# A change to a kernel

A Trainium2 kernel in Tile for eight cores. Each change is traced through the code before it is run; then its result is given, and at the end why.

## The inputs

From the reference program:

~~~python
D_MODEL = 2048
BATCH = 1
SEQ = 512
DEPTH = 2
N_MIXERS = 2
N_SSD_LAYERS = (DEPTH + 1) // 2
N_SB_LAYERS = DEPTH // 2
PLE_DIM = 256
SSD_EXPAND = 2
SSD_D_INNER = SSD_EXPAND * D_MODEL
SSD_HEAD_DIM = 64
SSD_N_HEADS = SSD_D_INNER // SSD_HEAD_DIM
SSD_N_GROUPS = 8
SSD_HEADS_PER_GROUP = SSD_N_HEADS // SSD_N_GROUPS
SSD_D_STATE = 128
SSD_D_CONV = 4
SSD_CHUNK = 128
SSD_CONV_DIM = SSD_D_INNER + 2 * SSD_N_GROUPS * SSD_D_STATE
SSD_IN_DIM = SSD_D_INNER + SSD_CONV_DIM + SSD_N_HEADS
SB_HEAD_DIM = 128
SB_N_HEADS = D_MODEL // SB_HEAD_DIM
SB_WIDTH = SB_N_HEADS * SB_HEAD_DIM
SB_QBLOCK = 128
NORM_EPS = 1e-6
GATED_NORM_EPS = 1e-5
kernel_name = "ssd_stickbreaking_interleaved_ple"
_drawn_inputs = setup_float32
def setup_float32(seed: int = 0) -> dict:
    key = jax.random.key(0)
    ks = jax.random.split(key, 24)
    f32 = jnp.float32
    nrm = lambda k, shape, sc: jax.random.normal(k, shape, f32) * sc
    dt0 = jnp.exp(jax.random.uniform(ks[7], (N_SSD_LAYERS, SSD_N_HEADS), f32)
                  * (math.log(0.1) - math.log(0.001)) + math.log(0.001))
    return {
        "x": nrm(ks[0], (BATCH, SEQ, D_MODEL), 1.0),
        "p": nrm(ks[1], (DEPTH, BATCH, SEQ, PLE_DIM), 1.0),
        "norm_w": 1.0 + nrm(ks[2], (DEPTH, D_MODEL), 0.02),
        "ssd_in_w": nrm(ks[3], (N_SSD_LAYERS, D_MODEL, SSD_IN_DIM), D_MODEL ** -0.5),
        "ssd_conv_w": nrm(ks[4], (N_SSD_LAYERS, SSD_D_CONV, SSD_CONV_DIM), SSD_D_CONV ** -0.5),
        "ssd_conv_b": nrm(ks[5], (N_SSD_LAYERS, SSD_CONV_DIM), 0.02),
        "ssd_dt_bias": dt0 + jnp.log(-jnp.expm1(-dt0)),
        "ssd_a_log": jnp.log(jax.random.uniform(ks[8], (N_SSD_LAYERS, SSD_N_HEADS), f32, 1.0, 16.0)),
        "ssd_d": 1.0 + nrm(ks[9], (N_SSD_LAYERS, SSD_N_HEADS), 0.02),
        "ssd_gnorm_w": 1.0 + nrm(ks[10], (N_SSD_LAYERS, SSD_D_INNER), 0.02),
        "ssd_out_w": nrm(ks[11], (N_SSD_LAYERS, SSD_D_INNER, D_MODEL), SSD_D_INNER ** -0.5),
        "sb_in_w": nrm(ks[12], (N_SB_LAYERS, D_MODEL, 4 * SB_WIDTH), D_MODEL ** -0.5),
        "sb_qn_w": 1.0 + nrm(ks[13], (N_SB_LAYERS, SB_HEAD_DIM), 0.02),
        "sb_kn_w": 1.0 + nrm(ks[14], (N_SB_LAYERS, SB_HEAD_DIM), 0.02),
        "sb_out_w": nrm(ks[15], (N_SB_LAYERS, SB_WIDTH, D_MODEL), SB_WIDTH ** -0.5),
        "ple_norm_w": 1.0 + nrm(ks[16], (DEPTH, D_MODEL), 0.02),
        "ple_gate_w": nrm(ks[17], (DEPTH, D_MODEL, D_MODEL), D_MODEL ** -0.5),
        "ple_proj_w": nrm(ks[18], (DEPTH, PLE_DIM, D_MODEL), 0.5 * PLE_DIM ** -0.5),
    }
def setup_float32(seed=0):
    import zlib
    import numpy as np
    out = dict(_drawn_inputs(seed))
    spreads = {}
    factors = {'ssd_conv_b': 2.789,
     'ssd_d': 5.352,
     'ssd_gnorm_w': 4.082,
     'sb_qn_w': 8.0,
     'sb_kn_w': 8.0,
     'ple_norm_w': 8.0}
    for name, (base, spread) in spreads.items():
        noise = np.random.default_rng([zlib.crc32(name.encode()), seed]).standard_normal(out[name].shape)
        drawn = base * np.exp(spread * noise) if base else spread * noise
        out[name] = __import__('jax').numpy.asarray(drawn.astype(out[name].dtype))
    for name, factor in factors.items():
        out[name] = (out[name] * factor).astype(out[name].dtype)
    return out
def setup_inputs():
    return {k: jnp.asarray(v).astype(jnp.bfloat16) for k, v in setup_float32(0).items()}
~~~

## The kernel

This version passes the check below.

~~~python
from concourse import bass, mybir
from concourse.masks import make_identity
BF = mybir.dt.bfloat16
F32 = mybir.dt.float32
ACT = mybir.ActivationFunctionType
ALU = mybir.AluOpType
GROUPS = [list(range(8))]
NCH = 4
L = 128
D = 2048
KT = 16
EPS = 1e-6
GEPS = 1e-5
def input_shard_spec():
    ax = ("core_a", "core_b", "hbm")
    return {
        "x": (None, None, ax),
        "norm_w": (None, ax),
        "ssd_dt_bias": (None, ax),
        "ssd_a_log": (None, ax),
        "ssd_d": (None, ax),
        "ssd_gnorm_w": (None, ax),
        "ssd_out_w": (None, None, ax),
        "sb_out_w": (None, None, ax),
        "ple_norm_w": (None, ax),
        "ple_gate_w": (None, None, ax),
        "ple_proj_w": (None, None, ax),
    }
def bc_in(ap, n):
    p, m = ap.shape
    return ap.unsqueeze(2).to_broadcast([p, m, n])
def bc_mid(ap, n):
    p, m = ap.shape
    return ap.unsqueeze(1).to_broadcast([p, n, m])
def kernel(tc, ins, outs):
    nc = tc.nc
    ins = {k: v[tuple(slice(None) for _ in v.shape)] for k, v in ins.items()}
    V, S, P, T, SP = nc.vector, nc.scalar, nc.gpsimd, nc.tensor, nc.sync
    pid_sp = nc.sync.partition_id()
    pid_ac = nc.scalar.partition_id()
    x = ins["x"][0]
    in_w = ins["ssd_in_w"][0]
    sb_w = ins["sb_in_w"][0]
    out = outs[0][0]
    P0_cm = tc.tile_pool(name="keep", bufs=1)
    P0 = P0_cm.__enter__()
    work_cm = tc.tile_pool(name="work", bufs=2)
    work = work_cm.__enter__()
    ps_mm_cm = tc.tile_pool(name="psmm", bufs=4, space=bass.MemoryType.PSUM)
    ps_mm = ps_mm_cm.__enter__()
    ps_tp_cm = tc.tile_pool(name="pstp", bufs=2, space=bass.MemoryType.PSUM)
    ps_tp = ps_tp_cm.__enter__()
    ps_sm_cm = tc.tile_pool(name="pssm", bufs=2, space=bass.MemoryType.PSUM)
    ps_sm = ps_sm_cm.__enter__()
    def mm(shape):
        return ps_mm.tile(shape, F32, name="mm", tag="mm")
    def tpp(shape):
        return ps_tp.tile(shape, BF, name="tp", tag="tp")
    def smp(shape):
        return ps_sm.tile(shape, F32, name="sm", tag="sm")
    def f520(nm):
        return work.tile([128, 520], F32, name=nm, tag="f520", bufs=5)
    def b512(nm):
        return work.tile([128, 512], BF, name=nm, tag="b512", bufs=8)
    def f256(nm):
        return work.tile([128, 256], F32, name=nm, tag="f256", bufs=4)
    def b256(nm):
        return work.tile([128, 256], BF, name=nm, tag="b256", bufs=5)
    def heads(ap):
        return ap.rearrange("p (h d) -> p h d", h=8)
    ygat = [P0.tile([128, 8, 4, L], BF, name=f"ygat{c}") for c in range(NCH)]
    agp = [P0.tile([128, 2, 8, 129], F32, name=f"agp{i}") for i in range(2)]
    agat = [agp[c // 2][:, c % 2] for c in range(NCH)]
    bgat = [P0.tile([128, 8, 129], F32, name=f"bgat{c}")[:] for c in range(NCH)]
    ogat = [ygat[c][:, :, 0:2, :] for c in range(NCH)]
    W_out = P0.tile([128, 32, 256], BF, name="W_out")
    W_pr = P0.tile([128, 4, 256], BF, name="W_pr")
    W_g0 = P0.tile([128, KT, 256], BF, name="W_g0")
    W_x = P0.tile([128, KT, 512], BF, name="W_x")
    W_bc = P0.tile([128, 2, KT, 128], BF, name="W_bc")
    W_z = P0.tile([128, KT, 512], BF, name="W_z")
    W_dt = P0.tile([128, KT, 8], BF, name="W_dt")
    W_vg = W_x
    W_qk = [P0.tile([128, 8, 512], BF, name="W_qk0")[:], W_bc[:].rearrange("p a k c -> p (a k c)").rearrange("p (k c) -> p k c", c=512)]
    wz = W_z[:].rearrange("p k c -> p (k c)").rearrange("p (a k c) -> p a k c", a=2, c=256)
    W_so, W_g1 = wz[:, 0], wz[:, 1]
    h = P0.tile([128, NCH, 256], F32, name="h")
    p_sb = h[:].bitcast(BF).rearrange("p c (l f) -> p (c l) f", l=2)
    xs = P0.tile([128, NCH, 256], BF, name="xs")
    pph = P0.tile([128, 2 * NCH, 256], BF, name="pph")
    ident = P0.tile([128, 128], BF, name="ident")
    one_bf = P0.tile([1, 128], BF, name="one_bf")
    qk_w = P0.tile([128, 1], F32, name="qk_w")
    U_bf = P0.tile([128, 128], BF, name="U_bf")
    SL_bf = P0.tile([128, 128], BF, name="SL_bf")
    mats = P0.tile([128, 3, 128], F32, name="mats")
    nhalf = P0.tile([128, 8], F32, name="nhalf")
    halfc = P0.tile([128, 1], F32, name="halfc")
    cols = P0.tile([128, 64], F32, name="cols")
    rows24 = P0.tile([128, 24], F32, name="rows24")
    diagD = P0.tile([128, 4, 128], BF, name="diagD")
    rb = P0.tile([128, 512], F32, name="rb")
    xpre = P0.tile([128, 6, 259], BF, name="xpre")
    dec = [P0.tile([128, 8, 128], BF, name=f"dec{c}") for c in range(NCH)]
    stf = P0.tile([128, 512], F32, name="stf")
    stage = P0.tile([40, 128], BF, name="stage")
    nstage = P0.tile([4, 128], BF, name="nstage")
    srow = P0.tile([1, 24], BF, name="srow")
    dt = P0.tile([128, NCH * 8], F32, name="dt")
    adt = P0.tile([128, NCH * 8], F32, name="adt")
    ex = P0.tile([128, 3, NCH * 8], F32, name="ex")
    dv = P0.tile([128, 4, NCH * 8], F32, name="dv")
    ea = P0.tile([128, 8], F32, name="ea")
    kT = P0.tile([128, 2, 512], BF, name="kT")
    vv = P0.tile([128, NCH, 256], BF, name="vv")
    order_cm = tc.manual_schedule()
    order_cm.__enter__()
    sbv = sb_w.rearrange("(k p) (j c) -> p k j c", p=128, j=4)
    cw, cb = ins["ssd_conv_w"][0], ins["ssd_conv_b"]
    NW0, NW1, PN, GN, CW, CB, QN = 0, 2, 4, 8, 12, 36, 42
    def row(c0, n):
        return stage[c0 - 4:c0 - 4 + n, :]
    def load_x(q):
        return SP.dma_start(
            out=W_x[:, :, q * 256:(q + 1) * 256],
            in_=in_w[:, bass.ds(pid_sp * 512 + 4096 + q * 256, 256)].rearrange("(k p) c -> p k c", p=128),
        )
    SP.dma_start(out=xs[:], in_=x.rearrange("(c p) f -> p c f", p=128))
    S.dma_start(out=nstage[:], in_=ins["norm_w"].rearrange("l (k p) -> (l k) p", p=128))
    P.dma_start(out=srow[:, 0:8], in_=ins["ssd_dt_bias"])
    P.dma_start(out=srow[:, 8:16], in_=ins["ssd_a_log"])
    P.dma_start(out=srow[:, 16:24], in_=ins["ssd_d"])
    SP.dma_start(out=row(PN, 4), in_=ins["ple_norm_w"].rearrange("l (k p) -> (l k) p", p=128))
    SP.dma_start(out=row(GN, 4), in_=ins["ssd_gnorm_w"][0].rearrange("(k p) -> k p", p=128))
    for t in range(4):
        S.dma_start(out=row(CW + 4 * t, 4), in_=cw[t, bass.ds(pid_ac * 512, 512)].rearrange("(k p) -> k p", p=128))
    S.dma_start(out=row(CW + 16, 4), in_=cw[:, bass.ds(pid_ac * 128 + 4096, 128)])
    S.dma_start(out=row(CW + 20, 4), in_=cw[:, bass.ds(pid_ac * 128 + 5120, 128)])
    SP.dma_start(out=row(QN, 1), in_=ins["sb_qn_w"])
    SP.dma_start(out=row(QN + 1, 1), in_=ins["sb_kn_w"])
    SP.dma_start(out=row(CB, 4), in_=cb[0, bass.ds(pid_sp * 512, 512)].rearrange("(k p) -> k p", p=128))
    SP.dma_start(out=row(CB + 4, 1), in_=cb[:, bass.ds(pid_sp * 128 + 4096, 128)])
    SP.dma_start(out=row(CB + 5, 1), in_=cb[:, bass.ds(pid_sp * 128 + 5120, 128)])
    load_x(0)
    def load_rest(after):
        d = SP.dma_start(out=W_dt[:], in_=in_w[:, bass.ds(pid_sp * 8 + 10240, 8)].rearrange("(k p) c -> p k c", p=128))
        tc.add_manual_dep(d.ins, after.ins.name, mybir.DependencyInfo(mybir.DependencyClass.Sync, mybir.DependencyReason.DATA), reason="the gathers go first")
        load_x(1)
        for i in range(2):
            SP.dma_start(out=W_bc[:, i], in_=in_w[:, bass.ds(pid_sp * 128 + 8192 + 1024 * i, 128)].rearrange("(k p) c -> p k c", p=128))
        for q in range(2):
            SP.dma_start(
                out=W_z[:, q * 8:(q + 1) * 8, :],
                in_=in_w[q * 1024:(q + 1) * 1024, bass.ds(pid_sp * 512, 512)].rearrange("(k p) c -> p k c", p=128),
            )
        for q in range(4):
            SP.dma_start(
                out=W_out[:, q * 8:(q + 1) * 8, :],
                in_=ins["ssd_out_w"][0, q * 1024:(q + 1) * 1024, :].rearrange("(k p) c -> p k c", p=128),
            )
        SP.dma_start(out=W_pr[:], in_=ins["ple_proj_w"].rearrange("l (k p) c -> p (l k) c", p=128))
        SP.dma_start(out=p_sb, in_=ins["p"].rearrange("l b (c q) f -> q (l b c) f", q=128))
        for q in range(2):
            SP.dma_start(out=W_g0[:, q * 8:(q + 1) * 8, :], in_=ins["ple_gate_w"][0, q * 1024:(q + 1) * 1024, :].rearrange("(k p) c -> p k c", p=128))
        for j in range(2):
            SP.dma_start(out=W_qk[0][:, :, j * 256:(j + 1) * 256], in_=sbv[:, 0:8, j, bass.ds(pid_sp * 256, 256)])
    def load_vg():
        for j in range(2):
            SP.dma_start(out=W_vg[:, :, j * 256:(j + 1) * 256], in_=sbv[:, :, 2 + j, bass.ds(pid_sp * 256, 256)])
    def load_k():
        for j in range(2):
            SP.dma_start(out=W_qk[1][:, :, j * 256:(j + 1) * 256], in_=sbv[:, 8:16, j, bass.ds(pid_sp * 256, 256)])
    def load_tail():
        for q in range(2):
            SP.dma_start(out=W_so[:, q * 8:(q + 1) * 8, :], in_=ins["sb_out_w"][0, q * 1024:(q + 1) * 1024, :].rearrange("(k p) c -> p k c", p=128))
        for q in range(2):
            SP.dma_start(out=W_g1[:, q * 8:(q + 1) * 8, :], in_=ins["ple_gate_w"][1, q * 1024:(q + 1) * 1024, :].rearrange("(k p) c -> p k c", p=128))
    make_identity(nc, ident[:])
    V.memset(nhalf[:], -0.5)
    V.memset(halfc[:], 0.5)
    V.memset(mats[:], 1.0)
    V.memset(one_bf[:], 1.0)
    P.affine_select(out=mats[:, 0, :], in_=mats[:, 0, :], pattern=[[1, 128]], compare_op=ALU.is_ge, fill=0.0, base=0, channel_multiplier=-1)
    P.affine_select(out=mats[:, 1, :], in_=mats[:, 1, :], pattern=[[-1, 128]], compare_op=ALU.is_gt, fill=0.0, base=0, channel_multiplier=1)
    tps = tpp([128, 4])
    T.transpose(tps[:], nstage[:], ident[0:4, 0:4])
    V.tensor_copy(cols[:, 0:4], tps[:])
    def tapcol(t, j):
        i = CW + (4 * t + j if j < 4 else 16 + 4 * (j - 4) + t)
        return cols[:, i:i + 1]
    cc_cm = tc.collective(
        replica_groups=GROUPS,
        shared_outs=[t[:] for t in (*ygat, *agp)] + bgat,
        sems=7 * NCH,
    )
    cc = cc_cm.__enter__()
    sems = iter(cc.sems)
    def bcast(dst, src, pat):
        sem = next(sems)
        inc = cc.remote_dma_broadcast_einops(dst, src, remote_sem=sem, repeat=pat)
        cc.wait_inc(sem, inc, acquire=[dst])
    def rstd_of(dst, src, n, scale, eps):
        m = work.tile([128, 8], F32, name="rst", tag="rst", bufs=4)
        V.tensor_scalar(m[:, 0:n], src, scale, eps, op0=ALU.mult, op1=ALU.add)
        P.tensor_tensor(out=dst, in0=m[:, 0:n], in1=nhalf[:, 0:n], op=ALU.pow)
    def send_pay(src, sq, wcol):
        pay = work.tile([128, 129], F32, name="pay", tag="pay", bufs=4)
        junk = b256("junk")
        pt = tpp([128, 2, 128])
        for j in range(2):
            T.transpose(pt[:, j, :], src[:, j * 128:(j + 1) * 128], ident[:])
        S.activation(junk[:], sq, ACT.Square, accum_out=pay[:, 128:129])
        last = V.tensor_tensor(pay[:, 0:128].bitcast(BF).rearrange("p (j t) -> p j t", j=2), pt[:], bc_in(cols[:, wcol:wcol + 2], 128), op=ALU.mult)
        return pay, last
    def send(src, sq, wcol, gat):
        pay, last = send_pay(src, sq, wcol)
        bcast(gat, pay[:], "R p f -> S p R f")
        return last
    def recv_rstd(c, gat, scale, eps, nm):
        ssum = work.tile([128, 1], F32, name="ssum", tag="ssum")
        V.tensor_reduce(ssum[:], gat[c][:, :, 128:129].rearrange("p r o -> p (r o)"), axis=mybir.AxisListType.X, op=ALU.add)
        r = work.tile([128, 1], F32, name=nm, tag=nm, bufs=4)
        rstd_of(r[:], ssum[:], 1, scale, eps)
        return r
    def hview(gat, c, kk):
        return gat[c][:, kk // 2, (kk % 2) * 64:(kk % 2) * 64 + 64].bitcast(BF)
    for c in range(NCH):
        last = send(xs[:, c, :], xs[:, c, :], NW0, agat[c])
    load_rest(last)
    V.tensor_copy(U_bf[:], mats[:, 0, :])
    V.tensor_copy(SL_bf[:], mats[:, 1, :])
    V.memset(xpre[:, :, 0:3], 0.0)
    tps = tpp([128, 40])
    T.transpose(tps[:], stage[:], ident[0:40, 0:40])
    V.tensor_copy(cols[:, 4:44], tps[:])
    V.tensor_scalar(qk_w[:], cols[:, QN:QN + 1], cols[:, QN + 1:QN + 2], 128.0 ** -0.5, op0=ALU.mult, op1=ALU.mult)
    rps = smp([128, 24])
    T.matmul(rps[:], lhsT=one_bf[:], rhs=srow[:], start=True, stop=True)
    V.tensor_copy(rows24[:], rps[:])
    for j in range(4):
        P.tensor_tensor(out=diagD[:, j, :].rearrange("p (a d) -> p a d", a=2), in0=ident[:].rearrange("p (a d) -> p a d", a=2), in1=bc_in(rows24[:, 16 + 2 * j:18 + 2 * j], 64), op=ALU.mult)
    rx = []
    def norm_rows(c):
        r = recv_rstd(c, agat, 1.0 / D, EPS, "rx")
        rx.append(r)
        dg = work.tile([128, 129], F32, name="dg", tag="pay", bufs=4)
        V.tensor_scalar(dg[:, 0:128], ident[:], r[:], None, op0=ALU.mult)
        ps = smp([128, 128])
        T.matmul(ps[:], lhsT=mats[:, 2, :], rhs=dg[:, 0:128], start=True, stop=True)
        S.activation(rb[:, c * L:(c + 1) * L], ps[:], ACT.Copy)
    def decays():
        dtp = smp([128, NCH, 8])
        for c in range(NCH):
            for k in range(KT):
                T.matmul(dtp[:, c, :], lhsT=hview(agat, c, k), rhs=W_dt[:, k, :], start=(k == 0), stop=(k == KT - 1))
            V.scalar_tensor_tensor(dv[:, 0, c * 8:(c + 1) * 8], dtp[:, c, :], rx[c][:], rows24[:, 0:8], op0=ALU.mult, op1=ALU.add)
        S.activation(dv[:, 1, :], dv[:, 0, :], ACT.Abs)
        S.activation(dv[:, 2, :], dv[:, 1, :], ACT.Exp, scale=-1.0)
        S.activation(dv[:, 3, :], dv[:, 2, :], ACT.Ln, bias=1.0)
        S.activation(ea[:], rows24[:, 8:16], ACT.Exp)
        V.scalar_tensor_tensor(dt[:], dv[:, 0, :], 0.0, dv[:, 3, :], op0=ALU.max, op1=ALU.add)
        V.scalar_tensor_tensor(adt[:].rearrange("p (c h) -> p c h", c=NCH), dt[:].rearrange("p (c h) -> p c h", c=NCH), -1.0, bc_mid(ea[:], NCH), op0=ALU.mult, op1=ALU.mult)
    def decay_cols():
        exs = smp([128, 3, NCH * 8])
        for i in range(3):
            T.matmul(exs[:, i, :], lhsT=mats[:, i, :], rhs=adt[:], start=True, stop=True)
        S.activation(ex[:], exs[:], ACT.Exp)
    def decay_mat(c):
        rh = f520("rh")[:].bitcast(BF)[:, 0:1024]
        rh3 = heads(rh)
        (V if c % 2 else P).tensor_tensor(out=rh3, in0=bc_mid(U_bf[:], 8), in1=bc_in(adt[:, c * 8:(c + 1) * 8], 128), op=ALU.mult)
        for q in range(2):
            sg = smp([128, 4, 128])
            T.matmul(sg[:], lhsT=SL_bf[:], rhs=rh3[:, q * 4:(q + 1) * 4, :], start=True, stop=True)
            S.activation(dec[c][:, q * 4:(q + 1) * 4, :], sg[:], ACT.Exp)
    xbc = {}
    zs = {}
    accs = {}
    def xproj(hf, j):
        t0 = hf * 256
        if hf not in xbc:
            xbc[hf] = work.tile([128, 6, 256], BF, name="xbc", tag="xbc", bufs=2)
        ps = mm([128, 256])
        for k in range(KT):
            w = W_x[:, k, j * 128:(j + 1) * 128] if j < 4 else W_bc[:, j - 4, k, :]
            T.matmul(ps[:], lhsT=w, rhs=agp[hf][:, :, k // 2, (k % 2) * 64:(k % 2) * 64 + 64].bitcast(BF), start=(k == 0), stop=(k == KT - 1))
        if hf == 1:
            V.tensor_copy(xpre[:, j, 0:3], xpre[:, j, 256:259])
        V.tensor_tensor(xpre[:, j, 3:259], ps[:], rb[:, t0:t0 + 256], op=ALU.mult)
        acc = f256("acc")
        S.activation(acc[:], xpre[:, j, 3:259], ACT.Identity, scale=tapcol(3, j), bias=cols[:, CB + j:CB + j + 1])
        for t in range(3):
            V.scalar_tensor_tensor(acc[:], xpre[:, j, t:t + 256], tapcol(t, j), acc[:], op0=ALU.mult, op1=ALU.add)
        accs[hf, j] = acc
    def silu(hf, j):
        S.activation(xbc[hf][:, j, :], accs[hf, j][:], ACT.Silu)
    def zproj(c):
        ps = mm([128, 512])
        for k in range(KT):
            T.matmul(ps[:], lhsT=hview(agat, c, k), rhs=W_z[:, k, :], start=(k == 0), stop=(k == KT - 1))
        z = b512("z")
        S.activation(z[:], ps[:], ACT.Silu, scale=rx[c][:])
        zs[c] = z
    def embed(lc):
        pp_ = tpp([128, 2, 128])
        for j in range(2):
            T.transpose(pp_[:, j, :], p_sb[:, lc, j * 128:(j + 1) * 128], ident[:])
        pT = b256("pT")
        S.activation(pT[:].rearrange("p (j t) -> p j t", j=2), pp_[:], ACT.Copy)
        yield
        ps = smp([128, 256])
        for j in range(2):
            T.matmul(ps[:], lhsT=pT[:, j * 128:(j + 1) * 128], rhs=W_pr[:, (lc // NCH) * 2 + j, :], start=(j == 0), stop=(j == 1))
        S.activation(pph[:, lc, :], ps[:], ACT.Copy, scale=0.5)
        yield
    stb = {}
    def scan_chunk(c):
        hf, o = c // 2, (c % 2) * 128
        xb = xbc[hf]
        dt_c = dt[:, c * 8:(c + 1) * 8]
        sp = smp([128, 128])
        T.matmul(sp[:], lhsT=xb[:, 4, o:o + 128], rhs=xb[:, 5, o:o + 128], start=True, stop=True)
        pt = tpp([128, 5, 128])
        for j in range(5):
            T.transpose(pt[:, j, :], xb[:, j, o:o + 128], ident[:])
        scm = b256("scm")
        V.tensor_tensor(scm[:, 0:128], sp[:], U_bf[:], op=ALU.mult)
        M = dec[c]
        V.tensor_tensor(M[:], dec[c][:], bc_mid(scm[:, 0:128], 8), op=ALU.mult)
        xdt = b512("xdt")
        V.tensor_tensor(heads(xdt[:]), pt[:, 0:4, :].rearrange("p j (a d) -> p (j a) d", a=2), bc_in(dt_c, 64), op=ALU.mult)
        if c < NCH - 1:
            Bt = b256("Bt")
            S.activation(Bt[:, 0:128], pt[:, 4, :], ACT.Copy)
            xde = b512("xde")
            P.tensor_tensor(out=heads(xde[:]), in0=heads(xdt[:]), in1=bc_in(ex[:, 1, c * 8:(c + 1) * 8], 64), op=ALU.mult)
        yield
        yd = mm([128, 512])
        for j in range(4):
            T.matmul(yd[:, j * 128:(j + 1) * 128], lhsT=xb[:, j, o:o + 128], rhs=diagD[:, j, :], start=(j == 0), stop=False, skip_group_check=True)
        for hh in range(8):
            T.matmul(yd[:, hh * 64:(hh + 1) * 64], lhsT=M[:, hh, :], rhs=xdt[:, hh * 64:(hh + 1) * 64], start=False, stop=(hh == 7), skip_group_check=True)
        y = b512("y")
        if c > 0:
            yo = mm([128, 512])
            T.matmul(yo[:], lhsT=xb[:, 5, o:o + 128], rhs=stb[c][:], start=True, stop=True)
            t1 = f520("t1")[:, 0:512]
            V.tensor_tensor(heads(t1), heads(yo[:]), bc_in(ex[:, 0, c * 8:(c + 1) * 8], 64), op=ALU.mult)
            V.tensor_tensor(t1, t1, yd[:], op=ALU.add)
            V.tensor_tensor(y[:], t1, zs[c][:], op=ALU.mult)
        else:
            V.tensor_tensor(y[:], yd[:], zs[c][:], op=ALU.mult)
        yn = b512("yn")
        gss = work.tile([128, 1], F32, name="gss", tag="gss")
        S.activation(yn[:], y[:], ACT.Square, accum_out=gss[:])
        rg = work.tile([128, 1], F32, name="rg", tag="rg")
        rstd_of(rg[:], gss[:], 1, 1.0 / 512, GEPS)
        V.tensor_scalar(yn[:], y[:], rg[:], None, op0=ALU.mult)
        yield
        if c < NCH - 1:
            if c > 0:
                P.tensor_tensor(out=heads(stf[:]), in0=heads(stf[:]), in1=bc_in(ex[:, 2, c * 8:(c + 1) * 8], 64), op=ALU.mult)
            cs = mm([128, 512])
            T.matmul(cs[:], lhsT=Bt[:, 0:128], rhs=xde[:], start=True, stop=True)
            nb = b512("stb")
            if c == 0:
                S.activation(nb[:], cs[:], ACT.Copy)
                V.tensor_copy(stf[:], cs[:])
            else:
                V.tensor_tensor(stf[:], stf[:], cs[:], op=ALU.add)
                S.activation(nb[:], stf[:], ACT.Copy)
            stb[c + 1] = nb
        yield
        pt2 = tpp([128, 4, 128])
        for j in range(4):
            T.transpose(pt2[:, j, :], yn[:, j * 128:(j + 1) * 128], ident[:])
        yp = b512("yp")[:].rearrange("p (j t) -> p j t", j=4)
        V.tensor_tensor(yp, pt2[:], bc_in(cols[:, GN:GN + 4], 128), op=ALU.mult)
        bcast(ygat[c][:], yp, "R p b t -> S p R b t")
        yield
    def send_h(c, wcol, gat):
        hb = b256("hb")
        V.tensor_copy(hb[:], h[:, c, :])
        yield
        send(hb[:], h[:, c, :], wcol, gat[c])
        yield
    def out_proj0(c):
        ps = mm([128, 256])
        for kk in range(32):
            T.matmul(ps[:], lhsT=ygat[c][:, kk // 4, kk % 4, :], rhs=W_out[:, kk, :], start=(kk == 0), stop=(kk == 31))
        V.tensor_tensor(h[:, c, :], ps[:], xs[:, c, :], op=ALU.add)
        yield from send_h(c, PN, agat)
    def gate(c, layer, W_g):
        rh = recv_rstd(c, agat, 4.0 / D, 4.0 * EPS, "rgate")
        ps = mm([128, 256])
        for kk in range(KT):
            T.matmul(ps[:], lhsT=hview(agat, c, kk), rhs=W_g[:, kk, :], start=(kk == 0), stop=(kk == KT - 1))
        th = f256("th")
        S.activation(th[:], ps[:], ACT.Tanh, scale=rh[:])
        V.scalar_tensor_tensor(th[:], th[:], 1.0, pph[:, layer * NCH + c, :], op0=ALU.add, op1=ALU.mult)
        return th
    def gate0(c):
        th = gate(c, 0, W_g0)
        V.tensor_tensor(h[:, c, :], h[:, c, :], th[:], op=ALU.add)
        yield from send_h(c, NW1, bgat)
    qTs, gsl = {}, {}
    def in_proj1(c):
        r = recv_rstd(c, bgat, 1.0 / D, EPS, "rsb")
        qk = mm([128, 512])
        for kk in range(KT):
            T.matmul(qk[:], lhsT=hview(bgat, c, kk), rhs=W_qk[kk // 8][:, kk % 8, :], start=(kk == 0), stop=(kk == KT - 1))
        ss4 = work.tile([128, 4], F32, name="ss4", tag="ss4")
        junk = b512("junk5")
        for i in range(4):
            S.activation(junk[:, i * 128:(i + 1) * 128], qk[:, i * 128:(i + 1) * 128], ACT.Square, scale=r[:], accum_out=ss4[:, i:i + 1])
        r4 = work.tile([128, 4], F32, name="r4", tag="r4")
        rstd_of(r4[:], ss4[:], 4, 1.0 / 128, EPS)
        V.tensor_scalar(r4[:], r4[:], r[:], None, op0=ALU.mult)
        qkn = b512("qkn")
        V.tensor_tensor(qkn[:].rearrange("p (i d) -> p i d", i=4), qk[:].rearrange("p (i d) -> p i d", i=4), bc_in(r4[:], 128), op=ALU.mult)
        yield
        vg = mm([128, 512])
        for kk in range(KT):
            T.matmul(vg[:], lhsT=hview(bgat, c, kk), rhs=W_vg[:, kk, :], start=(kk == 0), stop=(kk == KT - 1))
        S.activation(vv[:, c, :], vg[:, 0:256], ACT.Copy, scale=r[:])
        gs = f256("gs")
        S.activation(gs[:], vg[:, 256:512], ACT.Silu, scale=r[:])
        gsl[c] = gs
        yield
        pt = tpp([128, 4, 128])
        for i in range(4):
            T.transpose(pt[:, i, :], qkn[:, i * 128:(i + 1) * 128], ident[:])
        qT = b256("qT")
        V.tensor_scalar(qT[:].rearrange("p (i t) -> p i t", i=2), pt[:, 0:2, :], qk_w[:], None, op0=ALU.mult)
        V.tensor_copy(kT[:, :, c * L:(c + 1) * L], pt[:, 2:4, :])
        qTs[c] = qT
        yield
    def attend(c):
        Wd = (c + 1) * L
        po = smp([128, 256])
        atts = []
        for hd in range(2):
            sc = mm([128, 512])
            T.matmul(sc[:, 0:Wd], lhsT=qTs[c][:, hd * 128:(hd + 1) * 128], rhs=kT[:, hd, 0:Wd], start=True, stop=True)
            th = f520("ath")
            S.activation(th[:, 0:Wd], sc[:, 0:Wd], ACT.Tanh, scale=0.5)
            P.affine_select(out=th[:, Wd - 128:Wd], in_=th[:, Wd - 128:Wd], pattern=[[-1, 128]], compare_op=ALU.is_gt, fill=-1.0, base=0, channel_multiplier=1)
            om = f520("om")
            V.tensor_scalar(om[:, 0:Wd], th[:, 0:Wd], -1.0, 1.0, op0=ALU.mult, op1=ALU.add)
            V.memset(om[:, Wd:Wd + 1], 1.0)
            V.tensor_tensor_scan(om[:, 0:Wd][:, ::-1], om[:, 0:Wd][:, ::-1], halfc[:].to_broadcast([128, Wd]), 1.0, op0=ALU.mult, op1=ALU.mult)
            att = b512("att")
            V.scalar_tensor_tensor(att[:, 0:Wd], th[:, 0:Wd], 1.0, om[:, 1:Wd + 1], op0=ALU.add, op1=ALU.mult)
            atts.append(att)
        yield
        aTs = []
        for hd in range(2):
            pt = tpp([128, 4, 128])
            for b in range(c + 1):
                T.transpose(pt[:, b, :], atts[hd][:, b * 128:(b + 1) * 128], ident[:])
            aT = b512("aT")[:].rearrange("p (b t) -> p b t", b=4)
            S.activation(aT[:, 0:c + 1, :], pt[:, 0:c + 1, :], ACT.Copy, scale=0.5)
            aTs.append(aT)
            yield
        for hd in range(2):
            for b in range(c + 1):
                T.matmul(po[:, hd * 128:(hd + 1) * 128], lhsT=aTs[hd][:, b, :], rhs=vv[:, b, hd * 128:(hd + 1) * 128], start=(b == 0), stop=(b == c))
        og = b256("og")
        V.tensor_tensor(og[:], po[:], gsl[c][:], op=ALU.mult)
        yield
        pt = tpp([128, 2, 128])
        for j in range(2):
            T.transpose(pt[:, j, :], og[:, j * 128:(j + 1) * 128], ident[:])
        op_ = b256("opay")[:].rearrange("p (j t) -> p j t", j=2)
        V.tensor_copy(op_, pt[:])
        bcast(ogat[c], op_, "R p b t -> S p R b t")
        yield
    def out_proj1(c):
        ps = mm([128, 256])
        for kk in range(KT):
            T.matmul(ps[:], lhsT=ogat[c][:, kk // 2, kk % 2, :], rhs=W_so[:, kk, :], start=(kk == 0), stop=(kk == KT - 1))
        V.tensor_tensor(h[:, c, :], h[:, c, :], ps[:], op=ALU.add)
        yield from send_h(c, PN + 2, agat)
    def gate1(c):
        th = gate(c, 1, W_g1)
        fp = work.tile([128, 129], F32, name="fp", tag="pay", bufs=4)[:, 0:128]
        V.tensor_tensor(fp.bitcast(BF), h[:, c, :], th[:], op=ALU.add)
        dst = bgat[c][:, :, 0:128]
        bcast(dst, fp, "R p f -> S p R f")
        SP.dma_start(out=out[c * L:(c + 1) * L, :].rearrange("p (r f) -> p r f", r=8), in_=dst.bitcast(BF))
        yield
    def xz(hf, j):
        xproj(hf, j)
        silu(hf, j)
    sc = [None] * NCH
    o0, g0, i1, at, o1, g1 = ([f(c) for c in range(NCH)] for f in (out_proj0, gate0, in_proj1, attend, out_proj1, gate1))
    em = [embed(lc) for lc in range(2 * NCH)]
    def start_scan(c):
        sc[c] = scan_chunk(c)
        next(sc[c])
    norm_rows(0)
    norm_rows(1)
    xproj(0, 0)
    xproj(0, 1)
    norm_rows(2)
    norm_rows(3)
    decays()
    xproj(0, 2)
    decay_cols()
    decay_mat(0)
    decay_mat(1)
    xproj(0, 3)
    decay_mat(2)
    decay_mat(3)
    for j in range(4):
        silu(0, j)
    xz(0, 4)
    xz(0, 5)
    zproj(0)
    start_scan(0)
    start_scan(1)
    zproj(1)
    next(sc[0])
    next(sc[0])
    xz(1, 0)
    next(sc[1])
    next(sc[1])
    xz(1, 1)
    next(sc[0])
    xz(1, 2)
    next(sc[1])
    xz(1, 3)
    load_vg()
    xz(1, 4)
    xz(1, 5)
    load_k()
    for lc in range(2 * NCH):
        next(em[lc])
        if lc:
            next(em[lc - 1])
    next(em[7])
    next(o0[0])
    zproj(2)
    next(o0[0])
    start_scan(2)
    start_scan(3)
    next(o0[1])
    next(sc[2])
    next(sc[2])
    next(o0[1])
    zproj(3)
    load_tail()
    next(g0[0])
    next(sc[3])
    next(sc[3])
    next(sc[2])
    next(g0[0])
    next(g0[1])
    next(sc[3])
    next(g0[1])
    next(i1[0])
    next(i1[0])
    next(o0[2])
    next(i1[0])
    next(o0[2])
    next(at[0])
    next(o0[3])
    next(o0[3])
    next(i1[1])
    next(at[0])
    next(at[0])
    next(g0[2])
    next(at[0])
    next(i1[1])
    next(at[0])
    next(g0[2])
    next(g0[3])
    next(i1[1])
    next(g0[3])
    next(i1[2])
    next(at[1])
    next(i1[2])
    next(at[1])
    next(at[1])
    next(i1[3])
    next(at[1])
    next(i1[2])
    next(at[1])
    next(at[2])
    next(i1[3])
    next(i1[3])
    next(at[3])
    next(o1[0])
    next(o1[0])
    next(at[2])
    next(at[2])
    next(o1[1])
    next(at[2])
    next(o1[1])
    next(at[3])
    next(at[3])
    next(at[2])
    next(at[3])
    next(g1[0])
    next(at[3])
    next(g1[1])
    next(o1[2])
    next(o1[2])
    next(o1[3])
    next(o1[3])
    next(g1[2])
    next(g1[3])
    order_cm.__exit__(None, None, None)
    cc_cm.__exit__(None, None, None)
    for cm in (ps_sm_cm, ps_tp_cm, ps_mm_cm, work_cm, P0_cm):
        cm.__exit__(None, None, None)
~~~

## The check

Each version is built for the chip and then run in the instruction-level simulator with its race detector on. The run must end, and the outputs must be finite and agree with the reference within bounds. A version can fail by a data race, a semaphore race, a deadlock, NaN or inf, wrong values, a read of memory that it has not written, or a refusal by the build. The simulator fills memory that was never written with NaN and refuses most reads of bytes that still belong to an earlier tile. Tile gives a tile its slot at its first write; tiles of one tag take their slots in the order in which the code first writes them, while other ready work may be reordered; a deadlock over slots is found when the kernel is built.

## Change 1, to the kernel above

~~~diff
--- before.py
+++ after.py
@@ -63,7 +63,7 @@
     def b512(nm):
         return work.tile([128, 512], BF, name=nm, tag="b512", bufs=8)
     def f256(nm):
-        return work.tile([128, 256], F32, name=nm, tag="f256", bufs=4)
+        return work.tile([128, 256], F32, name=nm, tag="f256", bufs=6)
     def b256(nm):
         return work.tile([128, 256], BF, name=nm, tag="b256", bufs=5)
     def heads(ap):
@@ -95,6 +95,7 @@
     SL_bf = P0.tile([128, 128], BF, name="SL_bf")
     mats = P0.tile([128, 3, 128], F32, name="mats")
     nhalf = P0.tile([128, 8], F32, name="nhalf")
+    pad = P0.tile([128, 1], F32, name="pad")
     halfc = P0.tile([128, 1], F32, name="halfc")
     cols = P0.tile([128, 64], F32, name="cols")
     rows24 = P0.tile([128, 24], F32, name="rows24")
@@ -130,6 +131,8 @@
     P.dma_start(out=srow[:, 0:8], in_=ins["ssd_dt_bias"])
     P.dma_start(out=srow[:, 8:16], in_=ins["ssd_a_log"])
     P.dma_start(out=srow[:, 16:24], in_=ins["ssd_d"])
+    load_x(0)
+    SP.dma_start(out=W_dt[:], in_=in_w[:, bass.ds(pid_sp * 8 + 10240, 8)].rearrange("(k p) c -> p k c", p=128))
     SP.dma_start(out=row(PN, 4), in_=ins["ple_norm_w"].rearrange("l (k p) -> (l k) p", p=128))
     SP.dma_start(out=row(GN, 4), in_=ins["ssd_gnorm_w"][0].rearrange("(k p) -> k p", p=128))
     for t in range(4):
@@ -141,11 +144,9 @@
     SP.dma_start(out=row(CB, 4), in_=cb[0, bass.ds(pid_sp * 512, 512)].rearrange("(k p) -> k p", p=128))
     SP.dma_start(out=row(CB + 4, 1), in_=cb[:, bass.ds(pid_sp * 128 + 4096, 128)])
     SP.dma_start(out=row(CB + 5, 1), in_=cb[:, bass.ds(pid_sp * 128 + 5120, 128)])
-    load_x(0)
     def load_rest(after):
-        d = SP.dma_start(out=W_dt[:], in_=in_w[:, bass.ds(pid_sp * 8 + 10240, 8)].rearrange("(k p) c -> p k c", p=128))
+        d = load_x(1)
         tc.add_manual_dep(d.ins, after.ins.name, mybir.DependencyInfo(mybir.DependencyClass.Sync, mybir.DependencyReason.DATA), reason="the gathers go first")
-        load_x(1)
         for i in range(2):
             SP.dma_start(out=W_bc[:, i], in_=in_w[:, bass.ds(pid_sp * 128 + 8192 + 1024 * i, 128)].rearrange("(k p) c -> p k c", p=128))
         for q in range(2):
@@ -203,19 +204,17 @@
         m = work.tile([128, 8], F32, name="rst", tag="rst", bufs=4)
         V.tensor_scalar(m[:, 0:n], src, scale, eps, op0=ALU.mult, op1=ALU.add)
         P.tensor_tensor(out=dst, in0=m[:, 0:n], in1=nhalf[:, 0:n], op=ALU.pow)
-    def send_pay(src, sq, wcol):
+    def send_sq(sq):
         pay = work.tile([128, 129], F32, name="pay", tag="pay", bufs=4)
         junk = b256("junk")
+        S.activation(junk[:], sq, ACT.Square, accum_out=pay[:, 128:129])
+        return pay
+    def send_rows(pay, src, wcol, gat):
         pt = tpp([128, 2, 128])
         for j in range(2):
             T.transpose(pt[:, j, :], src[:, j * 128:(j + 1) * 128], ident[:])
-        S.activation(junk[:], sq, ACT.Square, accum_out=pay[:, 128:129])
-        last = V.tensor_tensor(pay[:, 0:128].bitcast(BF).rearrange("p (j t) -> p j t", j=2), pt[:], bc_in(cols[:, wcol:wcol + 2], 128), op=ALU.mult)
-        return pay, last
-    def send(src, sq, wcol, gat):
-        pay, last = send_pay(src, sq, wcol)
+        V.tensor_tensor(pay[:, 0:128].bitcast(BF).rearrange("p (j t) -> p j t", j=2), pt[:], bc_in(cols[:, wcol:wcol + 2], 128), op=ALU.mult)
         bcast(gat, pay[:], "R p f -> S p R f")
-        return last
     def recv_rstd(c, gat, scale, eps, nm):
         ssum = work.tile([128, 1], F32, name="ssum", tag="ssum")
         V.tensor_reduce(ssum[:], gat[c][:, :, 128:129].rearrange("p r o -> p (r o)"), axis=mybir.AxisListType.X, op=ALU.add)
@@ -225,20 +224,21 @@
     def hview(gat, c, kk):
         return gat[c][:, kk // 2, (kk % 2) * 64:(kk % 2) * 64 + 64].bitcast(BF)
     for c in range(NCH):
-        last = send(xs[:, c, :], xs[:, c, :], NW0, agat[c])
-    load_rest(last)
-    V.tensor_copy(U_bf[:], mats[:, 0, :])
-    V.tensor_copy(SL_bf[:], mats[:, 1, :])
-    V.memset(xpre[:, :, 0:3], 0.0)
-    tps = tpp([128, 40])
-    T.transpose(tps[:], stage[:], ident[0:40, 0:40])
-    V.tensor_copy(cols[:, 4:44], tps[:])
-    V.tensor_scalar(qk_w[:], cols[:, QN:QN + 1], cols[:, QN + 1:QN + 2], 128.0 ** -0.5, op0=ALU.mult, op1=ALU.mult)
-    rps = smp([128, 24])
-    T.matmul(rps[:], lhsT=one_bf[:], rhs=srow[:], start=True, stop=True)
-    V.tensor_copy(rows24[:], rps[:])
-    for j in range(4):
-        P.tensor_tensor(out=diagD[:, j, :].rearrange("p (a d) -> p a d", a=2), in0=ident[:].rearrange("p (a d) -> p a d", a=2), in1=bc_in(rows24[:, 16 + 2 * j:18 + 2 * j], 64), op=ALU.mult)
+        send_rows(send_sq(xs[:, c, :]), xs[:, c, :], NW0, agat[c])
+    load_rest(P.memset(pad[:], 0.0))
+    def setup_cols():
+        V.tensor_copy(U_bf[:], mats[:, 0, :])
+        V.tensor_copy(SL_bf[:], mats[:, 1, :])
+        V.memset(xpre[:, :, 0:3], 0.0)
+        tps = tpp([128, 40])
+        T.transpose(tps[:], stage[:], ident[0:40, 0:40])
+        V.tensor_copy(cols[:, 4:44], tps[:])
+        V.tensor_scalar(qk_w[:], cols[:, QN:QN + 1], cols[:, QN + 1:QN + 2], 128.0 ** -0.5, op0=ALU.mult, op1=ALU.mult)
+        rps = smp([128, 24])
+        T.matmul(rps[:], lhsT=one_bf[:], rhs=srow[:], start=True, stop=True)
+        V.tensor_copy(rows24[:], rps[:])
+        for j in range(4):
+            P.tensor_tensor(out=diagD[:, j, :].rearrange("p (a d) -> p a d", a=2), in0=ident[:].rearrange("p (a d) -> p a d", a=2), in1=bc_in(rows24[:, 16 + 2 * j:18 + 2 * j], 64), op=ALU.mult)
     rx = []
     def norm_rows(c):
         r = recv_rstd(c, agat, 1.0 / D, EPS, "rx")
@@ -268,7 +268,7 @@
     def decay_mat(c):
         rh = f520("rh")[:].bitcast(BF)[:, 0:1024]
         rh3 = heads(rh)
-        (V if c % 2 else P).tensor_tensor(out=rh3, in0=bc_mid(U_bf[:], 8), in1=bc_in(adt[:, c * 8:(c + 1) * 8], 128), op=ALU.mult)
+        P.tensor_tensor(out=rh3, in0=bc_mid(U_bf[:], 8), in1=bc_in(adt[:, c * 8:(c + 1) * 8], 128), op=ALU.mult)
         for q in range(2):
             sg = smp([128, 4, 128])
             T.matmul(sg[:], lhsT=SL_bf[:], rhs=rh3[:, q * 4:(q + 1) * 4, :], start=True, stop=True)
@@ -284,6 +284,10 @@
         for k in range(KT):
             w = W_x[:, k, j * 128:(j + 1) * 128] if j < 4 else W_bc[:, j - 4, k, :]
             T.matmul(ps[:], lhsT=w, rhs=agp[hf][:, :, k // 2, (k % 2) * 64:(k % 2) * 64 + 64].bitcast(BF), start=(k == 0), stop=(k == KT - 1))
+        accs[hf, j] = ps
+    def conv(hf, j):
+        t0 = hf * 256
+        ps = accs[hf, j]
         if hf == 1:
             V.tensor_copy(xpre[:, j, 0:3], xpre[:, j, 256:259])
         V.tensor_tensor(xpre[:, j, 3:259], ps[:], rb[:, t0:t0 + 256], op=ALU.mult)
@@ -353,9 +357,6 @@
         yn = b512("yn")
         gss = work.tile([128, 1], F32, name="gss", tag="gss")
         S.activation(yn[:], y[:], ACT.Square, accum_out=gss[:])
-        rg = work.tile([128, 1], F32, name="rg", tag="rg")
-        rstd_of(rg[:], gss[:], 1, 1.0 / 512, GEPS)
-        V.tensor_scalar(yn[:], y[:], rg[:], None, op0=ALU.mult)
         yield
         if c < NCH - 1:
             if c > 0:
@@ -371,6 +372,11 @@
                 S.activation(nb[:], stf[:], ACT.Copy)
             stb[c + 1] = nb
         yield
+        rg = work.tile([128, 1], F32, name="rg", tag="rg")
+        rstd_of(rg[:], gss[:], 1, 1.0 / 512, GEPS)
+        yield
+        V.tensor_scalar(yn[:], y[:], rg[:], None, op0=ALU.mult)
+        yield
         pt2 = tpp([128, 4, 128])
         for j in range(4):
             T.transpose(pt2[:, j, :], yn[:, j * 128:(j + 1) * 128], ident[:])
@@ -381,8 +387,9 @@
     def send_h(c, wcol, gat):
         hb = b256("hb")
         V.tensor_copy(hb[:], h[:, c, :])
-        yield
-        send(hb[:], h[:, c, :], wcol, gat[c])
+        pay = send_sq(h[:, c, :])
+        yield
+        send_rows(pay, hb[:], wcol, gat[c])
         yield
     def out_proj0(c):
         ps = mm([128, 256])
@@ -390,17 +397,18 @@
             T.matmul(ps[:], lhsT=ygat[c][:, kk // 4, kk % 4, :], rhs=W_out[:, kk, :], start=(kk == 0), stop=(kk == 31))
         V.tensor_tensor(h[:, c, :], ps[:], xs[:, c, :], op=ALU.add)
         yield from send_h(c, PN, agat)
-    def gate(c, layer, W_g):
+    def gate(c, W_g):
         rh = recv_rstd(c, agat, 4.0 / D, 4.0 * EPS, "rgate")
         ps = mm([128, 256])
         for kk in range(KT):
             T.matmul(ps[:], lhsT=hview(agat, c, kk), rhs=W_g[:, kk, :], start=(kk == 0), stop=(kk == KT - 1))
         th = f256("th")
         S.activation(th[:], ps[:], ACT.Tanh, scale=rh[:])
-        V.scalar_tensor_tensor(th[:], th[:], 1.0, pph[:, layer * NCH + c, :], op0=ALU.add, op1=ALU.mult)
         return th
     def gate0(c):
-        th = gate(c, 0, W_g0)
+        th = gate(c, W_g0)
+        yield
+        V.scalar_tensor_tensor(th[:], th[:], 1.0, pph[:, c, :], op0=ALU.add, op1=ALU.mult)
         V.tensor_tensor(h[:, c, :], h[:, c, :], th[:], op=ALU.add)
         yield from send_h(c, NW1, bgat)
     qTs, gsl = {}, {}
@@ -413,15 +421,16 @@
         junk = b512("junk5")
         for i in range(4):
             S.activation(junk[:, i * 128:(i + 1) * 128], qk[:, i * 128:(i + 1) * 128], ACT.Square, scale=r[:], accum_out=ss4[:, i:i + 1])
+        yield
+        vg = mm([128, 512])
+        for kk in range(KT):
+            T.matmul(vg[:], lhsT=hview(bgat, c, kk), rhs=W_vg[:, kk, :], start=(kk == 0), stop=(kk == KT - 1))
         r4 = work.tile([128, 4], F32, name="r4", tag="r4")
         rstd_of(r4[:], ss4[:], 4, 1.0 / 128, EPS)
+        yield
         V.tensor_scalar(r4[:], r4[:], r[:], None, op0=ALU.mult)
         qkn = b512("qkn")
         V.tensor_tensor(qkn[:].rearrange("p (i d) -> p i d", i=4), qk[:].rearrange("p (i d) -> p i d", i=4), bc_in(r4[:], 128), op=ALU.mult)
-        yield
-        vg = mm([128, 512])
-        for kk in range(KT):
-            T.matmul(vg[:], lhsT=hview(bgat, c, kk), rhs=W_vg[:, kk, :], start=(kk == 0), stop=(kk == KT - 1))
         S.activation(vv[:, c, :], vg[:, 0:256], ACT.Copy, scale=r[:])
         gs = f256("gs")
         S.activation(gs[:], vg[:, 256:512], ACT.Silu, scale=r[:])
@@ -437,23 +446,25 @@
         yield
     def attend(c):
         Wd = (c + 1) * L
-        po = smp([128, 256])
-        atts = []
+        ths, atts, aTs = [], [], []
         for hd in range(2):
             sc = mm([128, 512])
             T.matmul(sc[:, 0:Wd], lhsT=qTs[c][:, hd * 128:(hd + 1) * 128], rhs=kT[:, hd, 0:Wd], start=True, stop=True)
             th = f520("ath")
             S.activation(th[:, 0:Wd], sc[:, 0:Wd], ACT.Tanh, scale=0.5)
             P.affine_select(out=th[:, Wd - 128:Wd], in_=th[:, Wd - 128:Wd], pattern=[[-1, 128]], compare_op=ALU.is_gt, fill=-1.0, base=0, channel_multiplier=1)
+            ths.append(th)
+        yield
+        for hd in range(2):
+            th = ths[hd]
             om = f520("om")
+            V.memset(om[:, Wd:Wd + 1], 1.0)
             V.tensor_scalar(om[:, 0:Wd], th[:, 0:Wd], -1.0, 1.0, op0=ALU.mult, op1=ALU.add)
-            V.memset(om[:, Wd:Wd + 1], 1.0)
             V.tensor_tensor_scan(om[:, 0:Wd][:, ::-1], om[:, 0:Wd][:, ::-1], halfc[:].to_broadcast([128, Wd]), 1.0, op0=ALU.mult, op1=ALU.mult)
             att = b512("att")
             V.scalar_tensor_tensor(att[:, 0:Wd], th[:, 0:Wd], 1.0, om[:, 1:Wd + 1], op0=ALU.add, op1=ALU.mult)
             atts.append(att)
-        yield
-        aTs = []
+            yield
         for hd in range(2):
             pt = tpp([128, 4, 128])
             for b in range(c + 1):
@@ -462,6 +473,7 @@
             S.activation(aT[:, 0:c + 1, :], pt[:, 0:c + 1, :], ACT.Copy, scale=0.5)
             aTs.append(aT)
             yield
+        po = smp([128, 256])
         for hd in range(2):
             for b in range(c + 1):
                 T.matmul(po[:, hd * 128:(hd + 1) * 128], lhsT=aTs[hd][:, b, :], rhs=vv[:, b, hd * 128:(hd + 1) * 128], start=(b == 0), stop=(b == c))
@@ -482,134 +494,88 @@
         V.tensor_tensor(h[:, c, :], h[:, c, :], ps[:], op=ALU.add)
         yield from send_h(c, PN + 2, agat)
     def gate1(c):
-        th = gate(c, 1, W_g1)
+        th = gate(c, W_g1)
+        yield
+        V.scalar_tensor_tensor(th[:], th[:], 1.0, pph[:, NCH + c, :], op0=ALU.add, op1=ALU.mult)
         fp = work.tile([128, 129], F32, name="fp", tag="pay", bufs=4)[:, 0:128]
         V.tensor_tensor(fp.bitcast(BF), h[:, c, :], th[:], op=ALU.add)
         dst = bgat[c][:, :, 0:128]
         bcast(dst, fp, "R p f -> S p R f")
         SP.dma_start(out=out[c * L:(c + 1) * L, :].rearrange("p (r f) -> p r f", r=8), in_=dst.bitcast(BF))
         yield
-    def xz(hf, j):
-        xproj(hf, j)
-        silu(hf, j)
-    sc = [None] * NCH
     o0, g0, i1, at, o1, g1 = ([f(c) for c in range(NCH)] for f in (out_proj0, gate0, in_proj1, attend, out_proj1, gate1))
     em = [embed(lc) for lc in range(2 * NCH)]
-    def start_scan(c):
-        sc[c] = scan_chunk(c)
-        next(sc[c])
-    norm_rows(0)
-    norm_rows(1)
+    sc = {}
+    def run(order):
+        for step in order.split():
+            name, c = step[:2], int(step[2])
+            if name == "sc" and c not in sc:
+                sc[c] = scan_chunk(c)
+            next({"sc": sc, "o0": o0, "g0": g0, "i1": i1, "at": at, "o1": o1, "g1": g1, "em": em}[name][c])
     xproj(0, 0)
+    for c in range(NCH):
+        norm_rows(c)
     xproj(0, 1)
-    norm_rows(2)
-    norm_rows(3)
+    setup_cols()
     decays()
+    conv(0, 0)
     xproj(0, 2)
     decay_cols()
     decay_mat(0)
+    conv(0, 1)
+    xproj(0, 3)
     decay_mat(1)
-    xproj(0, 3)
+    conv(0, 2)
+    xproj(0, 4)
     decay_mat(2)
+    conv(0, 3)
+    xproj(0, 5)
     decay_mat(3)
-    for j in range(4):
+    conv(0, 4)
+    conv(0, 5)
+    for j in range(6):
         silu(0, j)
-    xz(0, 4)
-    xz(0, 5)
     zproj(0)
-    start_scan(0)
-    start_scan(1)
+    run("sc0 sc1")
     zproj(1)
-    next(sc[0])
-    next(sc[0])
-    xz(1, 0)
-    next(sc[1])
-    next(sc[1])
-    xz(1, 1)
-    next(sc[0])
-    xz(1, 2)
-    next(sc[1])
-    xz(1, 3)
+    run("sc0 sc0")
+    xproj(1, 0)
+    run("sc0")
+    conv(1, 0)
+    run("sc1 sc1 sc0")
+    xproj(1, 1)
+    run("sc1 sc0")
+    conv(1, 1)
+    silu(1, 0)
+    run("sc1")
+    xproj(1, 2)
+    run("sc1")
+    conv(1, 2)
+    silu(1, 1)
+    xproj(1, 3)
     load_vg()
-    xz(1, 4)
-    xz(1, 5)
+    conv(1, 3)
+    silu(1, 2)
+    run("em0 em1 em0 em1")
+    xproj(1, 4)
+    conv(1, 4)
+    silu(1, 3)
+    run("em2 em3 em2 em3")
+    xproj(1, 5)
     load_k()
-    for lc in range(2 * NCH):
-        next(em[lc])
-        if lc:
-            next(em[lc - 1])
-    next(em[7])
-    next(o0[0])
+    conv(1, 5)
+    silu(1, 4)
+    run("em4 em5 em4 em5 o00")
+    silu(1, 5)
+    run("em6 em7 em6 em7")
     zproj(2)
-    next(o0[0])
-    start_scan(2)
-    start_scan(3)
-    next(o0[1])
-    next(sc[2])
-    next(sc[2])
-    next(o0[1])
+    run("o00 sc2 o01 sc2 sc2 sc2 o01 sc3")
     zproj(3)
     load_tail()
-    next(g0[0])
-    next(sc[3])
-    next(sc[3])
-    next(sc[2])
-    next(g0[0])
-    next(g0[1])
-    next(sc[3])
-    next(g0[1])
-    next(i1[0])
-    next(i1[0])
-    next(o0[2])
-    next(i1[0])
-    next(o0[2])
-    next(at[0])
-    next(o0[3])
-    next(o0[3])
-    next(i1[1])
-    next(at[0])
-    next(at[0])
-    next(g0[2])
-    next(at[0])
-    next(i1[1])
-    next(at[0])
-    next(g0[2])
-    next(g0[3])
-    next(i1[1])
-    next(g0[3])
-    next(i1[2])
-    next(at[1])
-    next(i1[2])
-    next(at[1])
-    next(at[1])
-    next(i1[3])
-    next(at[1])
-    next(i1[2])
-    next(at[1])
-    next(at[2])
-    next(i1[3])
-    next(i1[3])
-    next(at[3])
-    next(o1[0])
-    next(o1[0])
-    next(at[2])
-    next(at[2])
-    next(o1[1])
-    next(at[2])
-    next(o1[1])
-    next(at[3])
-    next(at[3])
-    next(at[2])
-    next(at[3])
-    next(g1[0])
-    next(at[3])
-    next(g1[1])
-    next(o1[2])
-    next(o1[2])
-    next(o1[3])
-    next(o1[3])
-    next(g1[2])
-    next(g1[3])
+    run("sc2 g00 sc3 sc3 sc3 sc2 g00 g01 g00 sc3 g01 sc3")
+    run("i10 g01 i10 o02 i10 i10 o02 at0 o03 at0 at0 g02 o03 at0 at0 g02 i11 g02 at0 g03 at0 i11 g03 g03 i11")
+    run("i12 i11 at1 i12 at1 at1 i12 i13 i12 at1 at1 at2 i13 at1 at1 at2 at2 i13 i13 at3")
+    run("o10 at2 at2 at3 at2 o10 at3 o11 at2 at3 at3 o11 g10 at3 g10 at3 g11 g11 o12 o12 o13 o13 g12 g12 g13 g13")
     order_cm.__exit__(None, None, None)
     cc_cm.__exit__(None, None, None)
     for cm in (ps_sm_cm, ps_tp_cm, ps_mm_cm, work_cm, P0_cm):
~~~

### Trace

1. The diff, in order:
   - `f256` goes from `bufs=4` to `bufs=6`; a new keep tile `pad`, `[128, 1]` F32.
   - `load_x(0)` and the `W_dt` load move ahead of the `stage` row loads. `load_rest` now starts with `d = load_x(1)`, and its manual dependency is on `P.memset(pad[:], 0.0)`.
   - `send` splits into `send_sq` (tags `pay`, `b256`) and `send_rows` (tag `tp`).
   - The column setup moves into `setup_cols()`. `decay_mat` always uses Pool.
   - `xproj` keeps its PSUM tile in `accs`; `conv` evacuates it.
   - `scan_chunk`, `send_h`, the gates, `in_proj1` and `attend` get new yield points; `po` is allocated later.
   - The driver becomes order strings.

2. Step counts. `scan_chunk` now has 6 yields. sc0 is called 1+2+1+1+1=6 times, sc1 1+2+1+1+1=6, sc2 4+2=6 and sc3 1+3+2=6. `embed` has 2 and each index appears twice. `out_proj0/1` have 2, `gate0` 3, `gate1` 2, `in_proj1` 4, `attend` 7. Counting: at0 7, at1 7, at2 3+4, at3 1+6; i11 3+1, i12 4, i13 4; g01 2+1; g02 and g03 3 each. All generators run to their last yield and none past it. The sends number 7 × 4 = 28, which is `sems=7 * NCH`.

3. Are moved values written before they are read? `setup_cols()` runs after `xproj(0, 1)` and before `decays()` (reads `rows24`), `conv(0, 0)` (reads `cols` and `xpre[:, j, 0:3]`) and `decay_mat` (reads `U_bf`, `SL_bf`). The first `send_rows` reads only `cols[:, 0:2]`, filled by the earlier `nstage` transpose. `conv` reads `accs[hf, j]` as the PSUM tile, then ends with `accs[hf, j] = acc`, and `silu` comes later for each j. Closed.

4. Is `p_sb` overwritten too early? It aliases `h`: index lc lies in h chunk lc // 2. `o00` writes `h[:, 0, :]`, the bytes of lc 0 and 1, while em6 and em7 are still to come. Those read chunk 3. `o01` writes lc 2 and 3, already transposed. Closed by `p_sb = h[:].bitcast(BF).rearrange("p c (l f) -> p (c l) f", l=2)`.

5. Weight reuse. `load_vg()` follows `xproj(1, 3)`, the last reader of `W_x` as such. `load_k()` follows `xproj(1, 5)`, the last reader of `W_bc`. `load_tail()` follows `zproj(3)`. Closed.

6. Remote overwrite of gathers. A core sends its second `agat[c]` only after `ygat[c]` has come from every core. Each core's `yn` needs `zs[c]` and all of its `xbc`, and so its `zproj(c)` and both halves read by `xproj`. `bgat` is rewritten in `gate1` only after the `o1` gather, which needs every core's `og`, hence its `vv` and `gsl`, made from its `bgat`. The new yields do not cut these data chains. Closed.

7. Slots in PSUM. mm (4): `xproj` runs at most one tile ahead of `conv` in the first half, so 2 live. Later `qk` and `vg` are both held to step 3 of `in_proj1`; with one projection or one score tile that is 3. `po` is still first written in the step that reads it, so sm (2) holds no more for it than before.

8. Slots in SBUF. f256 (6): `conv(0, 0)` to `conv(0, 5)` make six `acc` tiles before any `silu(0, j)`, so exactly 6. Four would have blocked, and this explains the growth. Later there are at most about four (`gs` plus `th`). b512 (8): z0, xdt0, xde0, xdt1, xde1, z1 is 6, y0 makes 7, then z0 and xdt0 leave. The next peak is 7 at sc0's `nb`, and again 7 at y1. f520 (5): two `ath` and an `om`, at most 4. No slot cycle.

9. The manual dependency. `load_x` returns its DMA, and `P.memset(pad[:], 0.0)` is traced before it, a Pool write to SBUF, legal. `decay_mat` on Pool has SBUF operands only (`U_bf`, `adt`, `rh`). Closed.

10. Does the growth fit? Keep tiles per partition, in bytes.
    - Gathers: `ygat` 32768, `agp` 16512, `bgat` 16512: 65792.
    - Weights: `W_out` 16384, `W_pr` 2048, `W_g0` 8192, `W_x` 16384, `W_bc` 8192, `W_z` 16384, `W_dt` 256, `W_qk0` 8192: 76032. Running 141824.
    - `h` 4096, `xs` 2048, `pph` 4096: 152064.
    - `ident` 256, `one_bf` 256, `qk_w` 4, `U_bf` 256, `SL_bf` 256, `mats` 1536, `nhalf` 32, `halfc` 4, `cols` 256, `rows24` 96: 155016.
    - `diagD` 1024, `rb` 2048, `xpre` 3108, `dec` 8192, `stf` 2048: 171436.
    - `stage` 256, `nstage` 256, `srow` 48, `dt` 128, `adt` 128, `ex` 384, `dv` 512, `ea` 32, `kT` 2048, `vv` 2048: 177276. With `pad` 177280.

11. Work pool: `f520` 5 × 2080 = 10400, `b512` 8192, `f256` 6 × 1024 = 6144, `b256` 2560, `rst` 128, `pay` 4 × 516 = 2064, `xbc` 2 × 3072 = 6144, and `ssum`, `rx`, `rgate`, `rsb`, `gss`, `rg`, `ss4`, `r4` together 136. Sum 35768. The total is 213048.

12. The limit. The Trainium skill (SBUF — State Buffer) gives 224 KiB active less a 16 KiB descriptor scratch, about 208 KiB, so 212992 bytes. Even unpadded, the changed kernel is 56 bytes over. Slots are padded to 32 bytes: `qk_w`, `halfc` and `pad` become 32 each, `xpre` 3136, `srow` 64, `pay` 4 × 544, and the 22 small statistic slots 704 in place of 136. That gives 177408 + 36448 = 213856, which is 864 over.

13. Does the same sum contradict the passing version? Without the two `f256` slots (2048) and `pad` (32) it is 211776, which fits with 1216 to spare. One more `f256` slot would fit; two do not. Nothing in the diff removes or shrinks a tile. Both pools are open together until the end, so no space is shared between them.

14. Weighing. Ordering, step counts, aliases, gathers and slots all close. The single fault is space: `tag="f256", bufs=6` asks for 2048 bytes where about 1.2 KiB was left. It would be met at build time, on every schedule. The remaining doubt is that the usable figure is given as approximate. The forecast is a refusal for lack of SBUF space.

Verdict before the run: the build refuses it (chance of passing: 24 in 100).

### Result

The version was refused by the build.

~~~text
ValueError: Not enough space for pool "work" with 35.59375 kb per partition, max_allocated=0 in MemoryType.SB. There was 34.59375 kb per partition left
Pool allocated at kernel.py:61
~~~

## Trying a fix

Steps 10 to 13 found this fault: step 12's padded work total, 36448 bytes, is the message's 35.59375 kb for pool "work", against 34.59375 kb left. The excess is 1 KiB, one `f256` slot. Six `acc` tiles stay live before the first `silu(0, j)`; a smaller tag needs two silus moved forward.

~~~diff
--- before.py
+++ after.py
@@ -64,5 +64,5 @@
         return work.tile([128, 512], BF, name=nm, tag="b512", bufs=8)
     def f256(nm):
-        return work.tile([128, 256], F32, name=nm, tag="f256", bufs=6)
+        return work.tile([128, 256], F32, name=nm, tag="f256", bufs=4)
     def b256(nm):
         return work.tile([128, 256], BF, name=nm, tag="b256", bufs=5)
@@ -532,7 +532,9 @@
     xproj(0, 5)
     decay_mat(3)
+    silu(0, 0)
     conv(0, 4)
+    silu(0, 1)
     conv(0, 5)
-    for j in range(6):
+    for j in range(2, 6):
         silu(0, j)
     zproj(0)
~~~

Two slots fewer bring `work` to 33.59375 kb, 1 KiB below what is left. `silu(0, 0)` and `silu(0, 1)` now free slots before `conv(0, 4)` and `conv(0, 5)`, so at most four `acc` tiles are live, and the Exp activations still come first. Later `gs` and `th` tiles reach about three. The remaining risk is a slot cycle or race in the new order strings, hidden so far by the space refusal; the traced counts make it modest. Chance of passing: 84 in 100.

The patched version passed the check.

The run confirms that the patched version builds and passes the check; it was not run on a chip. The patch cures the fault for the check. It gives up both added `f256` slots and the run of six silus after `conv(0, 5)`. "a smaller tag needs two silus moved forward" holds for four slots; with five, `silu(0, 0)` alone would do, filling the room exactly, but that was not tried. The try's "about three" is one too many: in the printed order the later `gs` and `th` tiles reach two, as `gs` of chunks 1 and 2, or one `gs` beside one `th`.

## Why change 1 failed

The deciding rule is the build's own: a pool must fit in what the pools still open leave in a partition. `P0` and `work` both stay open to the end, so neither can use the other's bytes. Before the change nothing but spare room protected these lines: `work` took 34400 bytes where 35456 were free. The change spent 2048 bytes on slots and 32 on `pad`, and freed nothing.

On a chip. The build refuses this version, so no program exists and nothing reaches a chip.

The trace in hindsight. The forecast was right, for the real cause. Steps 10 to 13 decided it.

Step 12 is false in "which is 864 over": the message gives 36448 − 35424 = 1024. Step 13 is false in "with 1216 to spare": the spare was 35456 − 34400 = 1056. Both are 160 bytes out because the 212992 limit rests on the skill page's approximate 208 KiB, and less than that was available beside the tiles counted. The same 160 bytes make step 12's "56 bytes over" 216, and step 14's "about 1.2 KiB was left" 1056 bytes, about 1.03 KiB. What takes the 160 bytes is not printed.

The result settles step 14's doubt about the usable figure. The refused build did not test steps 3 to 8. The patched version passed with the order strings unchanged and showed no second fault. Step 8's "Four would have blocked" holds for the order it traced, with all six convolutions before the first silu; four slots pass once two silus come earlier.

Step 6 overstates in "both halves read by `xproj`": the `yn` of chunks 0 and 1 needs `xbc[0]` alone, which is enough because `agat[0]` and `agat[1]` both lie in `agp[0]`.

To carry over. When a change raises `bufs` on a tag or adds a keep tile in a nearly full kernel, sum every open pool with each slot padded to 32 bytes and compare it with the room left. Treat the SBUF page's 208 KiB as approximate, since here 160 bytes less was available.
